# A change to a kernel

A Trainium2 kernel in raw Bass. Each change is traced through the code before it is run; then its result is given, and at the end why.

## The inputs

From the reference program:

~~~python
D_MODEL = 1024
BATCH = 1
SEQ = 256
DEPTH = 2
N_A_LAYERS = DEPTH // 2
N_B_LAYERS = DEPTH - N_A_LAYERS
PLE_DIM = 256
SSM_DIM = D_MODEL
SSM_GROUP_DIM = 16
SSM_GROUPS = SSM_DIM // SSM_GROUP_DIM
SSM_STATE = 64
SSM_CHUNK = 128
N_HEADS = 8
HEAD_DIM = 64
Q_BLOCK = 128
REL_BUCKETS = 32
REL_MAX_EXACT = REL_BUCKETS // 2
REL_MAX_DIST = 128
D_FF = 2816
CONV_WIDTH = 3
NEG_INF = -1e30
EPS = 1e-6
A_HEADS = 8
A_KV_HEADS = 2
A_WIDTH = A_HEADS * HEAD_DIM
A_KV_WIDTH = A_KV_HEADS * HEAD_DIM
IDX_HEADS = 4
IDX_DIM = 64
IDX_SCALE = (IDX_HEADS * IDX_DIM) ** -0.5
TOPK_MAX = 256
POOL_WINDOWS = (2, 4, 8, 16)
POOL_GROUP = 128
POOL_WIDTH = POOL_GROUP * len(POOL_WINDOWS)
EVEN_MIX_WIDTH = A_WIDTH + POOL_WIDTH
EVEN_IN_COLS = A_WIDTH + 2 * A_KV_WIDTH + IDX_HEADS * IDX_DIM + IDX_DIM + IDX_HEADS + POOL_WIDTH
C_HEADS = 16
C_WIDTH = C_HEADS * HEAD_DIM
D_FF_2 = -(-8 * D_MODEL // (3 * 256)) * 256
N_EVEN = (DEPTH + 1) // 2
N_ODD = DEPTH // 2
def setup_inputs(seed=0):
    out = dict(first_inputs(seed))
    for name, value in second_inputs(seed + 1).items():
        if name != "x":
            out[name + "_2"] = value
    return out
def setup_inputs(seed=0):
    import zlib
    import numpy as np
    out = dict(_drawn_inputs(seed))
    spreads = {}
    factors = {'ssm_norm': 3.835,
     'ssm_lambda_re': 8.0,
     'lambda_q1': 3.418,
     'lambda_k1': 4.62,
     'lambda_q2': 2.94,
     'lambda_k2': 4.326,
     'ple_norm': 3.691,
     'ev_q_norm_g_2': 8.0,
     'ev_k_norm_g_2': 8.0}
    for name, (base, spread) in spreads.items():
        noise = np.random.default_rng([zlib.crc32(name.encode()), seed]).standard_normal(out[name].shape)
        drawn = base * np.exp(spread * noise) if base else spread * noise
        out[name] = __import__('jax').numpy.asarray(drawn.astype(out[name].dtype))
    for name, factor in factors.items():
        out[name] = (out[name] * factor).astype(out[name].dtype)
    return out
~~~

## The kernel

This version passes the check below. Parts that the changes do not touch are left out, as marked.

~~~python
import math
from contextlib import ExitStack
import numpy as np
import concourse.bass as bass
from concourse import mybir
P = 128
D = 1024
T = 256
KT = D // P
TT = T // P
FF = 2816
STEPS = FF // (2 * P)
# ... lines 13 to 26 left out
QUAD = 32
# ... lines 28 to 43 left out
for _name, _n in [("gain", len(GAINS) * KT), ("conv", 2 * 22 * 8), ("dskip", KT), ("qk", 2),
                  ("subln", 1), ("evqk", 2), ("lam", 4), ("pscale", 4), ("ones", P),
# ... lines 46 to 63 left out
        self.sem, self.n, self.i, self.per = sem, 0, None, 0
# ... lines 65 to 71 left out
class Counts:
# ... lines 73 to 78 left out
    def up(self, ins, name):
        c = self.of(name)
        c.n += 1
        ins.then_inc(c.sem, 1)
    def up_and_wait(self, ins, name):
        self.up(ins, name)
        self.eng.wait_ge(self.of(name).sem, self.of(name).value())
# ... lines 86 to 89 left out
    def wait(self, name, k=1):
        c = self.of(name)
        c.n += k
        self.eng.wait_ge(c.sem, c.value())
# ... lines 94 to 100 left out
def program(nc, a, out):
# ... lines 102 to 104 left out
    with ctx:
# ... lines 106 to 113 left out
        sq = sb("sq", [P, KT, T])
        par = sb("par", [P, N_COLS])
        rstd = sb("rstd", [P, T])
        tok = sb("tok", [P, 4])
# ... lines 118 to 126 left out
        up = [ctx.enter_context(nc.psum_tensor(f"up{i}", [P, 2, T], f32)) for i in range(2)]
        side = ctx.enter_context(nc.psum_tensor("side", [P, 2, 512], f32))
        aux = [side[:, i] for i in range(2)]
        eps, neg_lam, sub_g, lam_e = little[:, 0:1], little[:, 1:2], little[:, 2:3], little[:, 3:5]
# ... lines 131 to 133 left out
        ident, ones = pcol("ident"), pcol("ones")
# ... lines 135 to 137 left out
        def sem(name):
            if name not in sems:
                sems[name] = ctx.enter_context(nc.semaphore(name))
            return sems[name]
# ... lines 142 to 172 left out
        s_ab = s_in[:, 0].rearrange("p k (a b) -> p k a b", b=32)
# ... lines 174 to 181 left out
        (d_k, d_q, d_v, d_bias, d_tmp, d_sq, d_l, d_a, d_at, d_st, d_half) = carve(
            (KT, T), (KT, T), (TT, D), (HEADS, T), (3, 2 * T), (2, 2 * T), (2, 2 * T), (2, T),
            (2, 2 * T), (64,), (P,))
        at = KT * T * 2 + TT * D + HEADS * T + 12 * T + 8 * T + 64 + P
# ... lines 186 to 200 left out
        (k_k, k_q, k_v, k_mask, k_tri, k_z, k_t, k_b, k_a, k_out) = carve(
            (KT, T), (KT, T), (TT, D), (384,), (P,), (3, 768), (2, 768), (2, 768), (2, 768), (2, T))
# ... lines 203 to 223 left out
            load(RING - 1, slice(RING - 1, RING))
            def steady(first, turns):
                with sp.Fori(0, turns) as i:
                    for r in range(RING):
                        sp.wait_ge(sem("w_ready"), i * RING + (first - RING + r + 1))
                        load(r, bass.ds(i * RING + (first + r), 1))
            def listed(first, end):
                for s in range(first, end):
                    sp.wait_ge(sem("w_ready"), s - RING + 1)
                    load(s % RING, slice(streamed(s), streamed(s) + 1))
            first = START["qkv"] // RING * RING
            after = first + 3 * RING
            steady(RING, first // RING - 1)
            listed(first, after)
            steady(after, (N_SLOTS - after) // RING)
            listed(N_SLOTS // RING * RING, N_SLOTS)
            c = Counts(sp, sem)
            for m in range(KT):
                c.wait("x_ready", 8 * 9 + 1 if m == 0 else 1)
                sp.dma_start(out[m], x[:, m]).then_inc(dma["outd"], 16)
            sp.wait_ge(dma["outd"], 16 * KT)
        @block.gpsimd
        def _(pool):
            c = Counts(pool, sem)
            def low_part(s, k=0):
                c.wait("w_hi_ready")
                r, b = (s + k) % RING, (s + k) % SPLIT
                for q in range(QUARTERS):
                    cols = slice(q * 2048 // QUARTERS, (q + 1) * 2048 // QUARTERS)
                    ins = nc.gpsimd.tensor_tensor(w_lo[:, b, cols], ring[:, r, cols], w_hi[:, b, cols].bitcast(f32),
# ... lines 254 to 260 stand in the diff
                z, m = s_z[:, n % 2], s_m[:, n % 2]
                c.wait("s5_prod", 2)
                if n:
                    c.wait("s5_p", 3)
                c.up(nc.gpsimd.tensor_tensor(z[:, 0], z[:, 0], m[:, 1], ALU.add), "s5_sum")
                c.up(nc.gpsimd.tensor_tensor(z[:, 1], m[:, 0], z[:, 1], ALU.subtract), "s5_sum")
            first = START["glu"] + 2
            c.wait("w_hi_ready", first - START["glu"])
            c.wait("w_ready", first)
            low_part(first)
            borders = {START[f] + 2: u for f, u in (("ffn0", "ffn0"), ("ple0", "ple0"), ("kvq", "kv"), ("ffn1", "ffn1"),
                                                    ("ple1", "ple1"), ("evin", "even"), ("ffn2", "ffn2"),
                                                    ("qkv", "odd"), ("ffn3", "ffn3"))}
            def low_parts(first, end):
                cuts = [first] + [s for s in sorted(borders) if first < s < end] + [end]
                for a, b in zip(cuts, cuts[1:]):
                    if a in borders:
                        pool.wait_ge(sem("lo_ready"), KT * (UNIT[borders[a]] + 1))
                    steady(a, b)
            def steady(first, end):
                if end - first < 2 * RING:
                    for s in range(first, end):
                        low_part(s)
                    return
                turns = (end - first) // RING
                with pool.Fori(0, turns) as i:
                    c.enter(i, w_hi_ready=RING, w_ready=RING)
                    for k in range(RING):
                        low_part(first, k)
                    c.leave(turns)
                for s in range(first + turns * RING, end):
# ... lines 292 to 295 left out
            for g in range(4):
                wdt = 2 ** g
                c.up_and_wait(nc.gpsimd.tensor_tensor(dst[:, g:, 16:], src[:, g:, 16:], src[:, g:, 16 - wdt:16 + T - wdt],
                                                      ALU.add), "pool_step")
                src, dst = dst, e_pa if g % 2 == 0 else e_pb
            pool.wait_ge(dma["causal"], 48)
            for g in range(4):
                c.up(nc.gpsimd.tensor_tensor(e_cnt[:, g], e_cnt[:, g], (e_pa if g % 2 else e_pb)[:, g, 16:], ALU.mult),
                     "pool_step")
            pool.wait_ge(sem("pool_step"), c.of("pool_step").value())
            c.up(nc.gpsimd.tensor_tensor(e_cnt, e_cnt, e_u[:, :, 16:], ALU.subtract), "pooled")
            low_parts(START["evout"] + SPLIT, N_SLOTS)
        @block.scalar
        def _(act):
            c = Counts(act, sem)
            A = nc.scalar.activation
            ahead = [START["glu"]]
            def high_part(s, i=None):
                dyn = 0 if i is None else i
                act.wait_ge(ring_full[s % RING], dyn * 16 + 16 * (s // RING + 1))
                if s >= START["glu"] + SPLIT:
                    act.wait_ge(sem("mm_done"), dyn * RING + (s - SPLIT + 1))
                c.up(A(w_hi[:, s % SPLIT], ring[:, s % RING], ACT.Copy), "w_hi_ready")
            def high_parts_to(s):
                while ahead[0] <= min(s, N_SLOTS - 1):
                    high_part(ahead[0])
                    ahead[0] += 1
            def new_operand(name, squares=True):
                for m in range(KT):
                    c.up(A(hi(name)[:, m], x[:, m], ACT.Copy, scale=gain(name, m)), "hi_ready")
                    if squares:
                        c.up(A(sq[:, m], x[:, m], ACT.Square), "sq_ready")
            def from_psum(name, m, src, buf, scale=1.0):
                b = buf[:, m % 2]
                if m >= 2:
# ... lines 331 to 342 stand in the diff
                    c.up(A(tok[:, 2:4], aux[0][:, 0:2], ACT.Copy), "rstd_tok")
            act.dma_start(s_prep, a["s5_par"]).then_inc(dma["s5_par"], 16)
            act.dma_start(s_tmat, a["tmat"]).then_inc(dma["s5_t"], 16)
            act.wait_ge(dma["s5_par"], 16)
            w = s_small
            c.up(A(w[:, 0], s_prep[:, 2], ACT.Exp), "dt")
            c.wait("s5_mu")
            c.up(A(w[:, 8], w[:, 1], ACT.Exp), "mag")
            c.up(A(batch_order(w[:, 9]), pair_order(w[:, 1]), ACT.Exp, scale=2.0), "mag")
            c.wait("s5_turn")
            c.up(A(w[:, 6], w[:, 4], ACT.Sin, scale=TWO_PI), "s5_sc")
            c.up(A(w[:, 7], w[:, 4], ACT.Sin, scale=TWO_PI / 2), "s5_sc")
            act.wait_ge(dma["par"], 16)
            def s5_tables(g):
                q = slice(8 * g, 8 * g + 8)
                c.wait("s5_frac")
                c.up_and_wait(A(s_cs[:, q], s_sn[:, q], ACT.Sin, scale=TWO_PI / 2), "s5_sin")
                c.up(A(s_sn[:, q], s_sn[:, q], ACT.Sin, scale=-TWO_PI if g > 1 else TWO_PI), "s5_sin")
                c.up_and_wait(A(s_cs[:, q], s_cs[:, q], ACT.Square), "s5_sin")
                c.up(A(s_cs[:, q], s_cs[:, q], ACT.Copy, scale=-2.0, bias=1.0), "s5_tables")
            def decay(n):
                if n:
                    c.wait("s5_scan", 2)
                src = w[:, 9, 4 * n:4 * n + 4].unsqueeze(2).broadcast_to([P, 4, P - 1])
                c.up(A(s_r[:, :, 1:P], src, ACT.Copy), "s5_r")
            def s5_turns(g):
                for q in range(8 * g, 8 * g + 8):
                    c.up(A(s_cs[:, q], s_tmat, ACT.Copy, scale=w[:, 5, q:q + 1]), "s5_u")
                act.wait_ge(sem("s5_u"), c.of("s5_u").value())
                q = slice(8 * g, 8 * g + 8)
                c.up(A(s_sn[:, q], s_cs[:, q], ACT.Copy, bias=ROUND), "s5_round")
            c.wait("s5_bt_ps", 2)
            b_ps = [acc[:, 2 * r:2 * r + 2].rearrange("p a (b c) -> p (a b) c", c=32) for r in range(2)]
            for r in range(2):
                for h in range(2):
                    part, cols = own(b_ps[r], h)
                    c.up(A(own(s_bn, h)[0][:, r], part[:, :, cols], ACT.Copy, scale=1.0 - 2.0 * r), "s5_bn")
            act.wait_ge(dma["x"], 16)
            for m in range(KT):
                c.up(A(ssm_x[:, m], x[:, m], ACT.Copy, scale=gain("ssm", m)), "ssm_ready")
            act.wait_ge(dma["s5_c"], 16)
            for h in range(2):
                part, cols = own(s_craw, h)
                c.up(A(own(s_cn, h)[0], part[:, :, :, cols], ACT.Copy), "s5_cn")
            for r in range(2):
                c.up(A(s_bt[:, r], b_ps[r], ACT.Copy, scale=1.0 - 2.0 * r), "s5_bt")
            for m in range(KT):
# ... lines 390 to 396 stand in the diff
                c.wait("s5_ab_ps")
                c.up(A(s_in[:, 0, r], acc[:, 2 * r:2 * r + 2].rearrange("p a b -> p (a b)"), ACT.Copy), "s5_ab_sb")
            act.wait_ge(dma["s5_t"], 16)
            act.wait_ge(sem("s5_zero"), 2)
            decay(0)
            s5_tables(1)
            c.wait("k0_ps")
            for q in range(4):
                r = slice(32 * q, 32 * q + 32)
                c.up(A(s_k0[r, :, r], side[r, 0, 0:T].rearrange("p (m c) -> p m c", c=32), ACT.Copy), "k0_sb")
            act.wait_ge(sem("s5_cm"), 8)
            s5_turns(2)
            decay(1)
            s5_turns(3)
            decay(2)
            s5_tables(2)
            high_parts_to(START["glu"])
            decay(3)
            s5_tables(3)
            def s5_act(m):
                c.wait("s5_ysum")
                b = s_y[:, m % 2]
                c.up_and_wait(A(b, b, ACT.Gelu_apprx_tanh), "act_step")
                c.up(A(hi("s5")[:, m], b, ACT.Copy), "hi_ready")
            s5_act(0)
            for n in range(4, KT):
                decay(n)
                s5_act(n - 3)
            act.wait_ge(sem("s5_p"), 3 * KT)
            s5_act(KT - 3)
            high_parts_to(START["glu"] + 1)
# ... lines 428 to 430 left out
            def operand_tile(name, m):
                c.wait("x_ready")
                c.up(A(hi(name)[:, m], x[:, m], ACT.Copy, scale=gain(name, m)), "hi_ready")
                c.up(A(sq[:, m], x[:, m], ACT.Square), "sq_ready")
# ... lines 435 to 442 left out
            def ffn(l, end):
                S = START[f"ffn{l}"]
                def tile(parity, part):
# ... lines 446 to 448 left out
                    c.up(A(opnd[1][:, 0, 2 * parity + part], h_ps, ACT.Copy), "h_hi")
# ... lines 450 to 458 left out
                rms()
# ... lines 460 to 474 left out
            def pe_operand(l):
                act.wait_ge(dma[f"pe{l}"], 16)
                for k in range(2):
                    c.up(A(opnd[1][:, 0, 6 + k], f_pe[:, k], ACT.Copy), "pe_hi")
            def ple(l, ends):
                S = START[f"ple{l}"]
                high_parts_to(S + 3)
                rms()
# ... lines 483 to 495 left out
            def head_norms(n, count, raw, sqb, sq_r, first, banks):
                if n < count:
# ... lines 498 to 500 left out
                    c.up_and_wait(A(sqb[:, n % 2], raw[:, n % 3], ACT.Square), "act_step")
                    if n:
                        act.wait_ge(sem("hn_ssq"), first + n)
                    c.up(A(sq_r[:, 0], sqb[:, n % 2], ACT.Copy), "hn_sq")
                if 1 <= n <= count:
# ... lines 506 to 509 left out
                    c.up_and_wait(A(b, banks[(n - 1) % 2], ACT.Ln, scale=1.0 / HD, bias=eps), "hn_ln")
                    c.up(A(b, b, ACT.Exp, scale=-0.5), "hn_rstd")
            def softmax_exp(n, lbuf, st):
# ... lines 513 to 515 left out
                for e in range(2):
                    L = lbuf[:, b].rearrange("p (c k) -> p c k", c=2)[:, e, 0:nk]
                    c.up(A(L, L, ACT.Exp, bias=st[:, 40 + 2 * b + e:41 + 2 * b + e],
                           accum_out=st[:, 44 + 2 * b + e:45 + 2 * b + e]), "exps")
            def attn_copy(n, at, per):
# ... lines 521 to 523 left out
                for j in range(per):
                    t = (n // 2) % 2
                    dst = at[:, per * t + j].rearrange("p (k q) -> p k q", k=2)[:, 0:nk, (n % 2) * P:(n % 2) * P + P]
                    c.up(A(dst, src[:, j, 0:nk], ACT.Copy), "at_sb")
# ... lines 528 to 536 left out
            rms(True)
# ... lines 538 to 541 left out
            c.up(A(d_half_r, d_half, ACT.Copy), "half_r")
            for n in range(8):
# ... lines 544 to 547 left out
                head_norms(n, 8, d_tmp, d_sq, d_sq_r, 0, [aux[0], aux[1]])
            high_parts_to(S + 14)
            for n in range(2 * HEADS + 10):
                if n % 2 and 7 <= n < 2 * HEADS + 7:
                    h = (n - 7) // 2
                    c.wait("pv")
                    c.up(A(sq[:, h], aux[h % 2][:, 0:T], ACT.Copy), "o_raw")
                    c.up(A(d_q[:, h], aux[h % 2][:, 0:T], ACT.Square), "o_sq")
                if n % 2 and 9 <= n < 2 * HEADS + 9:
                    h = (n - 9) // 2
                    c.wait("o_ssq")
                    c.up_and_wait(A(d_q[:, h], aux[h % 2][:, T:2 * T], ACT.Ln, scale=1.0 / P, bias=eps), "o_ln")
                    c.up(A(d_q[:, h], d_q[:, h], ACT.Exp, scale=-0.5), "o_rstd")
                if n % 2 and n >= 11:
                    c.wait("o_norm")
                    c.up(A(hi("diff")[:, (n - 11) // 2], sq[:, (n - 11) // 2], ACT.Copy, scale=sub_g), "hi_ready")
# ... lines 564 to 567 left out
                if n == 0:
                    head_norms(8, 8, d_tmp, d_sq, d_sq_r, 0, [aux[0], aux[1]])
# ... lines 570 to 581 left out
            rms(True)
            e_relu = e_at.rearrange("p a b -> p (a b)").rearrange("p (q h k) -> p q h k", q=2, h=4)
            for n in range(3 + 1):
# ... lines 585 to 589 left out
                if n == 0:
                    act.wait_ge(dma["halves"], 32)
                    c.up(A(e_half_r, e_half, ACT.Copy), "half_r")
                head_norms(n, 3, e_tmp, e_sq, e_sq_r, 8, [aux[0], aux[1]])
            high_parts_to(S + 9)
            for n in range(8 + 5):
# ... lines 596 to 599 left out
                if n >= 6 and n % 2 == 0:
                    c.wait("pv")
                    h = n // 2 - 3
                    from_psum("mixed", h, aux[h % 2][:, 0:T], e_out)
# ... lines 604 to 613 left out
            rms(True)
            for t in range(STICK_HALVES):
# ... lines 616 to 619 left out
                    c.wait("log_a")
                    if p >= 2:
                        c.wait("stick_pv")
                    c.up(A(k_a[:, p % 2], k_z[:, p % 3], ACT.Exp), "a_sb")
                p = stick_pair(t - 1)
                if p is not None:
                    c.wait("z_abs")
                    b = k_t[:, p % 2]
                    c.up_and_wait(A(b, b, ACT.Exp, scale=-1.0), "act_step")
                    c.up(A(b, b, ACT.Ln, bias=1.0), "log1p")
                p = stick_pair(t - 4)
                if p is not None:
                    act.wait_ge(sem("stick_pv"), p + 1)
                    from_psum("stick", p, aux[p % 2][:, 0:T], k_out)
            residual("ffn3", START["out"])
            ffn(3, None)
        @block.vector
        def _(dve):
            c = Counts(dve, sem)
            V = nc.vector
            def step(ins):
                c.up_and_wait(ins, "dve_step")
            def low_tile(name, m):
                c.wait("hi_ready")
                c.up(V.scalar_tensor_tensor(lo(name)[:, m], x[:, m], gain(name, m), hi(name)[:, m].bitcast(f32),
                                            ALU.mult, ALU.subtract), "lo_ready")
            def low_of(name, m, buf):
                c.wait("hi_ready")
                c.up(V.tensor_tensor(lo(name)[:, m], buf[:, m % 2], hi(name)[:, m].bitcast(f32), ALU.subtract),
                     "lo_ready")
            def over_rms(dst, u):
# ... lines 651 to 656 stand in the diff
            def also(ins):
                c.up(ins, "dve_step")
            dve.wait_ge(dma["s5_par"], 16)
            c.wait("dt")
            c.up_and_wait(TTo(w[:, 1], lr, w[:, 0], ALU.mult), "s5_mu")
            also(TTo(w[:, 2], li, w[:, 0], ALU.mult))
            step(TTo(w[:, 17], lr, lr, ALU.mult))
            also(V.tensor_scalar(w[:, 2], w[:, 2], 1.0 / (2.0 * math.pi), None, ALU.mult))
            step(TTo(w[:, 18], li, li, ALU.mult))
            also(V.tensor_scalar(w[:, 3], w[:, 2], ROUND, -ROUND, ALU.add, ALU.add))
            step(TTo(w[:, 17], w[:, 17], w[:, 18], ALU.add))
            step(TTo(w[:, 4], w[:, 2], w[:, 3], ALU.subtract))
            c.tell("s5_turn")
            also(V.tensor_scalar(w[:, 2], w[:, 4], 2.0, None, ALU.mult))
            step(V.reciprocal(w[:, 17], w[:, 17]))
            step(V.tensor_scalar(w[:, 3], w[:, 2], ROUND, -ROUND, ALU.add, ALU.add))
            step(TTo(batch_order(w[:, 5]), pair_order(w[:, 2]), pair_order(w[:, 3]), ALU.subtract))
            dve.wait_ge(dma["par"], 16)
            step(TTo(tok[:, 0:2], pcol("lam")[:, 0:2], pcol("lam")[:, 2:4], ALU.mult))
            c.up(V.tensor_scalar(sub_g, pcol("subln"), 1.0 - LAM_INIT, None, ALU.mult), "lam_prod")
            def w_low(s):
                c.wait("w_hi_ready")
                c.up(TTo(w_lo[:, s % SPLIT], ring[:, s % RING], w_hi[:, s % SPLIT].bitcast(f32), ALU.subtract), "w_ready")
            def evacuate(s):
                dve.wait_ge(sem("mm_done"), START["w_in"] + s + 1)
                dst = sq[:, 2 * s:2 * s + 2].rearrange("p a (s j) -> p a s j", s=2)
                src = up[s % 2][:].rearrange("p a (j s) -> p a s j", s=2)
                r = by_parity(rstd[:]).unsqueeze(1).broadcast_to([P, 2, 2, P])
                c.up_and_wait(TTo(dst, src, r, ALU.mult), "up_free")
                c.tell("w_ready")
            def complex_product(dst0, dst1, src, f0, f1, op0, op1, name):
# ... lines 688 to 695 left out
                dve.wait_ge(sem(name), c.of(name).value())
            def turns(g):
                q = slice(8 * g, 8 * g + 8)
                step(TTo(s_cs[:, q], s_tmat.unsqueeze(1).broadcast_to([P, 8, P]),
                         w[:, 5, q].unsqueeze(2).broadcast_to([P, 8, P]), ALU.mult))
                step(V.tensor_scalar(s_sn[:, q], s_cs[:, q], ROUND, -ROUND, ALU.add, ALU.add))
                step(TTo(s_sn[:, q], s_cs[:, q], s_sn[:, q], ALU.subtract))
                c.tell("s5_frac")
            def less_whole(g):
                q = slice(8 * g, 8 * g + 8)
                c.wait("s5_round")
                c.up(STT(s_sn[:, q], s_sn[:, q], -ROUND, s_cs[:, q], ALU.add, ALU.subtract), "s5_frac")
            c.wait("mag", 2)
            c.wait("s5_sc", 2)
            step(TTo(w[:, 16], w[:, 7], w[:, 7], ALU.mult))
            also(V.tensor_scalar(w[:, 16], w[:, 16], -2.0, 1.0, ALU.mult, ALU.add))
            step(TTo(w[:, 11], w[:, 6], w[:, 8], ALU.mult))
            also(TTo(w[:, 10], w[:, 16], w[:, 8], ALU.mult))
            step(TTo(w[:, 19], w[:, 11], li, ALU.mult))
            also(STT(w[:, 18], w[:, 10], -1.0, lr, ALU.add, ALU.mult))
            step(TTo(w[:, 2], w[:, 11], lr, ALU.mult))
            also(TTo(w[:, 18], w[:, 18], w[:, 19], ALU.add))
            step(STT(w[:, 3], w[:, 10], -1.0, li, ALU.add, ALU.mult))
            also(TTo(w[:, 12], w[:, 18], w[:, 17], ALU.mult))
            step(TTo(w[:, 2], w[:, 2], w[:, 3], ALU.subtract))
            also(TTo(w[:, 18], w[:, 12], w[:, 10], ALU.mult))
            step(TTo(w[:, 13], w[:, 2], w[:, 17], ALU.mult))
            also(TTo(w[:, 2], w[:, 12], w[:, 11], ALU.mult))
            also(TTo(w[:, 19], w[:, 13], w[:, 11], ALU.mult))
            step(TTo(w[:, 3], w[:, 13], w[:, 10], ALU.mult))
            also(TTo(w[:, 14], w[:, 18], w[:, 19], ALU.subtract))
# ... lines 727 to 733 stand in the diff
            complex_product(s5_cm[:, 0, 0], s5_cm[:, 1, 0], s_cn, 12, 13, ALU.subtract, ALU.add, "s5_cm")
            complex_product(s5_cm[:, 0, 1], s5_cm[:, 1, 1], s_cn, 14, 15, ALU.subtract, ALU.add, "s5_cm")
            c.wait("rstd")
            evacuate(0)
            turns(1)
            def both(table, n):
                return table[:, 4 * n:4 * n + 4].unsqueeze(1).broadcast_to([P, 2, 4, P])
            def s5_products(n):
                if n % 2 == 0:
                    c.wait("s5_tables")
                c.wait("s5_bu")
                if n >= 2:
                    dve.wait_ge(sem("s5_p"), 3 * (n - 1))
                b = n % 2
                bu = acc[:, 2 * b:2 * b + 2].rearrange("p e (i k t) -> p k (e i) t", i=2, k=2)
                cs, sn = (both(t, n) for t in (s_cs, s_sn))
                c.up(TTo(s_z[:, b], cs, bu, ALU.mult), "s5_prod")
                c.up(TTo(s_m[:, b], sn, bu, ALU.mult), "s5_prod")
            def s5_scan(n):
                if n < KT - 1:
                    c.wait("s5_sum", 2)
                else:
                    z, m = s_z[:, n % 2], s_m[:, n % 2]
                    also(TTo(z[:, 0], z[:, 0], m[:, 1], ALU.add))
                    step(TTo(z[:, 1], m[:, 0], z[:, 1], ALU.subtract))
                c.wait("s5_r")
                for k in range(2):
                    z = flat(s_z[:, n % 2, k])
                    ins = V.tensor_tensor_scan(z, flat(s_r), z, 0.0, ALU.mult, ALU.add)
                    c.up(ins, "s5_scan")
                dve.wait_ge(sem("s5_scan"), 2 * n + 2)
# ... lines 765 to 774 left out
            def s5_output(m):
# ... lines 776 to 778 left out
                c.up(STT(by_parity(s_y[:, m % 2]), sq[:, m].rearrange("p (s j) -> p s j", s=2), pcol("dskip", m, 1),
# ... lines 780 to 810 left out
            for m in range(KT):
# ... lines 812 to 814 left out
                c.up_and_wait(V.tensor_tensor(x[:, m], x[:, m], f_h[:, 0], ALU.add), "x_ready")
                low_tile("ffn0", m)
            def ffn(l, end):
# ... lines 818 to 822 left out
                c.wait("rstd")
                def tile(s, k, u, i, n, parity, part):
                    dve.wait_ge(sem("mm_done"), s + k + 1 if i is None else i * 6 + (s + k + 1))
                    if conv:
                        over_rms(f_u[:, 0:2, 2:258], u)
                        for t, o in ((0, gate_ps), (1, val_ps)):
# ... lines 829 to 838 left out
                            if t == 0:
                                c.up_and_wait(ins, "g_ready")
# ... lines 841 to 846 left out
                    c.up_and_wait(V.tensor_tensor(h_ps, f_gg[:, 0], val_ps, ALU.mult), "h_raw")
                    hh, hl = opnd[1][:, 0, 2 * parity + part], opnd[1][:, 1, 2 * parity + part]
                    c.wait("h_hi")
                    c.up_and_wait(V.tensor_tensor(hl, h_ps, hh.bitcast(f32), ALU.subtract), "h_ready")
# ... lines 851 to 862 left out
                for m in range(KT):
                    if m % 2 == 0:
                        c.wait("acc_bank") if m < KT - 2 else dve.wait_ge(sem("mm_done"), S + 33)
                    c.up_and_wait(V.tensor_tensor(x[:, m], x[:, m], acc[:, m // 2, (m % 2) * T:(m % 2) * T + T],
# ... lines 867 to 876 left out
            def ple(l, ends):
                S = START[f"ple{l}"]
                u0 = BANK[f"ple{l}"]
                c.wait("rstd")
                for g in range(4):
# ... lines 882 to 888 left out
                    for e in range(2):
                        m = 2 * g + e
                        c.up_and_wait(V.tensor_tensor(x[:, m], x[:, m], f_c[:, b + e], ALU.add), "x_ready")
# ... lines 892 to 897 left out
            def residual(name, S, u0):
                for g in range(4):
                    dve.wait_ge(sem("mm_done"), S + g + 1)
                    for e in range(2):
                        m = 2 * g + e
                        c.up_and_wait(V.tensor_tensor(x[:, m], x[:, m], up[(u0 + g) % 2][:, e], ALU.add), "x_ready")
# ... lines 904 to 906 left out
            def values(s, u, dst, n):
                dve.wait_ge(sem("mm_done"), s + 1)
                for t in range(TT):
                    step(V.tensor_scalar(dst[:, t], up[u][:, t, 0:n], tok[:, 2 + t:3 + t], None, ALU.mult))
# ... lines 911 to 917 left out
            def softmax_head(n, lbuf, st, bias):
# ... lines 919 to 923 left out
                c.up_and_wait(V.scalar_tensor_tensor(L, S2, HD ** -0.5, bias.unsqueeze(1).broadcast_to([P, 2, nk]),
# ... lines 925 to 949 left out
            for g in range(4):
                values(S + g, (u0 + g) % 2, d_v[:, :, g * 256:(g + 1) * 256], 256)
                c.tell("up_free")
                if g == 1:
                    c.wait("bias_ps")
                    c.up(V.tensor_copy(d_row, aux[0][0:HEADS, 0:384]), "bias_sb")
            c.wait("rstd")
            def diff_normed(n):
                c.wait("hn_rstd")
                dst = (d_k if n % 2 == 0 else d_q)[:, 2 * (n // 2):2 * (n // 2) + 2]
                c.up_and_wait(V.scalar_tensor_tensor(dst, d_tmp[:, n % 3].rearrange("p (a t) -> p a t", a=2),
# ... lines 961 to 971 left out
            for n in range(2 * HEADS + 10):
                if n < 2 * HEADS:
                    h = n // 2
                    bias = d_bias[:, h, 0:T] if n % 2 else d_bias[:, h, P:T]
                    softmax_head(n, d_l, d_st, bias)
# ... lines 977 to 980 left out
                if n % 2 == 0 and 10 <= n < 2 * HEADS + 10:
# ... lines 982 to 984 left out
                    c.up(V.tensor_tensor(sq[:, h], sq[:, h], d_q[:, h], ALU.mult), "o_norm")
                if n % 2 and n >= 11:
# ... lines 987 to 989 left out
                    c.up(V.scalar_tensor_tensor(lo("diff")[:, h], sq[:, h], sub_g, hi("diff")[:, h].bitcast(f32),
# ... lines 991 to 999 left out
            for t in range(TT):
                step(V.tensor_scalar(e_v[:, t], up[u0 % 2][:, t, 0:P], tok[:, 2 + t:3 + t], None, ALU.mult))
                step(V.tensor_scalar(e_w[:, t], up[u0 % 2][:, t, P:P + 4], tok[:, 2 + t:3 + t], 1.0 / 16,
                                     ALU.mult, ALU.mult))
            c.tell("up_free")
            c.wait("rstd")
            def even_normed(n):
# ... lines 1007 to 1009 left out
                if n == 0:
                    c.up_and_wait(V.scalar_tensor_tensor(e_k, src[:, 0], pcol("evqk", 0, 1), bc[:, 0],
                                                         ALU.mult, ALU.mult), "qk_ready")
                else:
                    c.up_and_wait(V.scalar_tensor_tensor(e_q[:, 2 * n - 2:2 * n], src, pcol("evqk", 1, 1), bc,
# ... lines 1015 to 1069 left out
            c.wait("rstd")
# ... lines 1071 to 1081 left out
            for t in range(STICK_HALVES):
# ... lines 1083 to 1095 left out
                if p is not None:
# ... lines 1097 to 1099 left out
                    c.up_and_wait(V.scalar_tensor_tensor(heads(k_z[:, p % 3]), acc[:, 0:2, 0:384], HD ** -0.5, mask,
# ... lines 1101 to 1111 left out
        def _(pe):
            c = Counts(pe, sem)
            MM = nc.tensor.matmul
# ... lines 1115 to 1123 left out
            def three(o, l_hi, l_lo, r_hi, r_lo, start, stop):
                MM(o, l_hi, r_hi, start=start, stop=False, skip_group_check=True)
                MM(o, l_lo, r_hi, start=False, stop=False, skip_group_check=True)
                return MM(o, l_hi, r_lo, start=False, stop=stop, skip_group_check=True)
            def square_sums(h):
                c.wait("sq_ready", KT // 2)
                for q in range(4):
                    ins = MM(aux[1][QUAD * q:QUAD * q + QUAD, 0:T], ones[:, 0:QUAD], sq[:, 4 * h + q],
                             start=(h == 0), stop=(h == 1), tile_position=(0, QUAD * q), skip_group_check=True)
                if h:
                    c.up(ins, "ssq")
            def all_sums():
                c.wait("ssq_sb")
                c.up(MM(aux[1][:, 0:T], ones, rstd[:], start=True, stop=True, skip_group_check=True), "ssq_all")
            def token_rstd(norms):
                c.wait("rstd", norms)
                for t in range(TT):
                    ins = MM(aux[0][:, t:t + 1], rstd[:, t * P:(t + 1) * P], ident[:, 0:1],
                             start=(t == 0), stop=(t == TT - 1), skip_group_check=True)
                c.up(ins, "tok_ps")
            def between(k, fold, tokens):
                if fold and k == 0:
                    all_sums()
                if tokens and k == 3:
                    token_rstd(tokens)
            def up_slot(name, s, i=None, fresh=False, sums=False, fold=False, tokens=0):
# ... lines 1150 to 1152 left out
                for k in range(KT):
# ... lines 1154 to 1160 left out
                    if sums and k == KT // 2 - 1:
                        square_sums(0)
                    between(k, fold, tokens)
                c.up(ins, "mm_done")
                if sums:
                    square_sums(1)
# ... lines 1167 to 1181 left out
            def token_slot(name, s, fresh=False, fold=False, tokens=0):
                slot_ready(s)
                o = bank()
                b = s % SPLIT
                for k in range(KT):
                    if fresh:
                        c.wait("hi_ready")
                        c.wait("lo_ready")
                    for t in range(TT):
                        w = slice(2 * k * P, (2 * k + 2) * P)
                        q = slice(t * P, (t + 1) * P)
                        ins = three(o[:, t], hi(name)[:, k, q], lo(name)[:, k, q], w_hi[:, b, w], w_lo[:, b, w],
                                    k == 0 and t == 0, k == KT - 1)
                    if fresh and k == KT // 2 - 1:
                        square_sums(0)
                    between(k, fold, tokens)
                c.up(ins, "mm_done")
                if fresh:
                    square_sums(1)
            def down_slot(s, ops, first, last, i=None, each=False, added=None):
                slot_ready(s, i)
                b = s % SPLIT
                for m in range(KT):
                    if added is not None and m % 2 == 0:
                        pe.wait_ge(sem("x_ready"), added + m + 2)
                    for k in range(2):
                        w = slice((8 * k + m) * P, (8 * k + m + 1) * P)
                        ins = three(acc[:, m // 2, (m % 2) * T:(m % 2) * T + T], w_hi[:, b, w], w_lo[:, b, w],
                                    opnd[1][:, 0, ops + k], opnd[1][:, 1, ops + k],
                                    first and k == 0 and m % 2 == 0, last and k == 1)
                    if each and m % 2 and m < KT - 1:
# ... lines 1213 to 1220 stand in the diff
                    if fresh:
                        c.wait("ssm_ready")
                    for m in range(2):
                        ins = MM(o[:, m], ring[:, s, (2 * k + m) * P:(2 * k + m + 1) * P], ssm_x[:, k],
                                 start=(k == 0 and m == 0), stop=(k == KT - 1), skip_group_check=True)
                if ks[-1] == KT - 1:
                    c.up(ins, "mm_done")
            def whole_bank(s):
                pe.wait_ge(ring_full[s], 16)
                return bank()
            front, rest = range(KT // 2), range(KT // 2, KT)
            def s5_transposed(src, name):
                for r in range(2):
                    for m in range(KT):
                        o = acc[:, 2 * r + m // 4, (m % 4) * P:(m % 4) * P + P]
                        ins = nc.tensor.transpose(o, src(r, m), ident)
# ... lines 1237 to 1250 stand in the diff
                for m in range(KT):
                    for r in range(2):
                        for q in range(4):
                            ins = MM(side[32 * q:32 * q + 32, 0, 32 * m:32 * m + 32], s_bt[:, r, 4 * m + q],
                                     s5_cm[:, r, 0, 4 * m + q], start=(r == 0), stop=(r == 1),
                                     tile_position=(0, 32 * q), skip_group_check=True)
                c.up(ins, "k0_ps")
            def s5_in(n):
                M, b = n // 2, n % 2
                if b == 0:
                    c.wait("up_free")
                if n >= 2:
                    c.wait("s5_prod", 2)
                for s in range(2):
                    for i in range(2):
                        for r in range(2):
                            for e in range(2):
                                q, m = 2 * b + e, 2 * M + i
                                rows = slice(32 * q, 32 * q + 32)
                                at = (2 * i + r) * P
                                ins = MM(acc[:, q, at:at + P], s_in[rows, s, r, m * P:(m + 1) * P],
                                         sq[rows, m, s * P:(s + 1) * P], start=(s == 0 and i == 0 and r == 0),
                                         stop=(s == 1), skip_group_check=True)
                c.up(ins, "s5_bu")
            def s5_out(n):
                M, b = n // 2, n % 2
                def bank(i):
                    return side[:, M % 2, i * T:i * T + T]
                if b == 0:
                    if M >= 2:
                        c.wait("s5_ysum", 2)
                    for i in range(2):
                        MM(bank(i)[:, 0:P], s_k0[:, 2 * M + i], sq[:, 2 * M + i, 0:P], start=(i == 0), stop=False,
                           skip_group_check=True)
                for k, v in enumerate((s_pc[:, n % 2, 0], s_pc[:, n % 2, 1], s_ps[:, n % 2, 0], s_ps[:, n % 2, 1])):
# ... lines 1286 to 1288 left out
                    for i in range(2):
                        for odd in range(2):
                            for e in range(2):
# ... lines 1292 to 1295 left out
                                ins = MM(o, s5_cm[:, r, 1 - odd, pair], rhs, start=False, stop=(k == 3),
                                         tile_position=(0, 32 * q), skip_group_check=True)
# ... lines 1298 to 1365 left out
            def head_stats(n, sq_r, half_r, banks):
# ... lines 1367 to 1370 left out
                MM(banks[n % 2], half_r, sq_r[:, 0], start=True, stop=False, skip_group_check=True)
                c.up(MM(banks[n % 2], half_r, sq_r[:, 1], start=False, stop=True, skip_group_check=True), "hn_ssq")
# ... lines 1373 to 1383 left out
            def head_values(h, o, v, at, rows):
                MM(o[:, 0:T], v[:, 0], at[:, 0:T], start=True, stop=False, skip_group_check=True)
                return MM(o[:, P:T], v[:, 1], at[:, T + P:2 * T], start=False, stop=True, skip_group_check=True)
# ... lines 1387 to 1391 left out
            token_slot("kv", S + 1, fold=True, tokens=4)
            pe.wait_ge(dma["bias_oh"], 16)
            c.wait("rstd_tok")
            c.up(MM(aux[0][0:HEADS, 0:384], d_oh[:, 384:384 + HEADS], d_oh[:, 0:384], start=True, stop=True), "bias_ps")
# ... lines 1396 to 1400 left out
            def diff_scores(n):
# ... lines 1402 to 1404 left out
                for e in range(2):
                    r = slice(HD * e, HD * e + HD)
                    ins = MM(acc[:, 2 * (n % 2) + e, 0:P * (qb + 1)], d_q[r, h, qb * P:(qb + 1) * P],
                             d_k[r, h, 0:P * (qb + 1)], start=True, stop=True)
                c.up(ins, "scores")
            for n in range(8 + 1):
# ... lines 1411 to 1416 left out
                if n >= 1:
                    head_stats(n - 1, d_sq_r, d_half_r, [aux[0], aux[1]])
            def diff_values(h):
# ... lines 1420 to 1422 left out
                ins = head_values(h, aux[h % 2], d_v[:, :, h * P:(h + 1) * P], d_at[:, h % 2], P)
                c.up(ins, "pv")
            for n in range(2 * HEADS + 7):
# ... lines 1426 to 1438 left out
                if n % 2 == 0 and n >= 8:
                    h = n // 2 - 4
                    c.wait("o_sq")
                    c.up(MM(aux[h % 2][:, T:2 * T], ones, d_q[:, h], start=True, stop=True), "o_ssq")
# ... lines 1443 to 1454 left out
            banks = [aux[0], aux[1]]
            up_slot("even", S + 1, fold=True, tokens=3)
# ... lines 1457 to 1459 left out
            def index_scores(qb):
                c.wait("idx_relu" if qb else "idx_ready")
                for h in range(4):
                    r = slice(HD * (h % 2), HD * (h % 2) + HD)
                    ins = MM(acc[:, h, 0:P * (qb + 1)],
# ... lines 1465 to 1479 left out
            def even_scores(n):
# ... lines 1481 to 1483 left out
                for e in range(2):
                    r = slice(HD * e, HD * e + HD)
                    ins = MM(acc[:, 2 * (n % 2) + e, 0:P * (qb + 1)], e_q[r, h, qb * P:(qb + 1) * P],
# ... lines 1487 to 1489 left out
            for n in range(8 + 4):
# ... lines 1491 to 1498 left out
                if n >= 5 and n % 2:
# ... lines 1500 to 1503 left out
                    for e in range(2):
                        v = aux[h % 2][HD * e:HD * e + HD]
                        at = e_at[:, 2 * (h % 2) + e]
                        MM(v[:, 0:T], e_v[:, 0, HD * e:HD * e + HD], at[:, 0:T], start=True, stop=False,
                           tile_position=(0, HD * e), skip_group_check=True)
                        ins = MM(v[:, P:T], e_v[:, 1, HD * e:HD * e + HD], at[:, T + P:2 * T], start=False, stop=True,
                                 tile_position=(0, HD * e), skip_group_check=True)
                    c.up(ins, "pv")
                if n == 9:
                    c.wait("scores_read", 2)
                    c.wait("pooled")
                    for m in range(4):
                        c.up(MM(acc[:, m, 0:T], e_pw[:, m], e_cnt[:, m], start=True, stop=True), "pool_ps")
# ... lines 1517 to 1523 left out
            def stick_half(i, half, o):
# ... lines 1525 to 1543 left out
                if i == 0:
                    square_sums(half)
            def stick_logits(p):
# ... lines 1547 to 1549 left out
                for q in range(2):
                    for e in range(2):
                        r = slice(HD * e, HD * e + HD)
                        ins = MM(acc[:, e, q * T:T + q * P], k_k[r, p, q * P:q * P + P], k_q[r, p, q * P:T],
                                 start=True, stop=True, skip_group_check=True)
                c.up(ins, "z_ps")
            def stick_remain(p):
# ... lines 1557 to 1559 left out
                for e in range(2):
                    o, b = acc[:, 2 + e], k_b[:, p % 2, 384 * e:384 * e + 384]
                    MM(o[:, 0:T], k_tri, b[:, 0:T], start=True, stop=False, skip_group_check=True)
                    MM(o[:, P:T], ones, b[:, T:T + P], start=False, stop=False, skip_group_check=True)
                    ins = MM(o[:, T:T + P], k_tri, b[:, T:T + P], start=False, stop=True, skip_group_check=True)
                c.up(ins, "remain")
            def stick_values(p):
# ... lines 1567 to 1570 left out
                for q in range(2):
                    for e in range(2):
                        h, r = 2 * p + e, HD * e
                        ins = MM(aux[p % 2][r:r + HD, q * P:T], k_v[:, q, h * HD:(h + 1) * HD],
                                 k_a[:, p % 2, 384 * e + q * T:384 * e + T + q * P], start=(q == 0), stop=(q == 1),
                                 tile_position=(0, r), skip_group_check=True)
# ... lines 1577 to 1610 left out
def _down(rows):
    return rows.reshape(2, P, D).transpose(1, 0, 2).reshape(P, 2048)
# ... lines 1613 to 1621 left out
def _stream(i):
    s = [_up(c) for c in _pieces(i["ssm_w_in"][0])]
    glu = i["ssm_w_glu"][0]
    s += [_up(glu[:, m * P:(m + 1) * P], glu[:, D + m * P:D + (m + 1) * P]) for m in range(KT)]
# ... lines 1626 to 1635 left out
    s += [_up(c) for c in _pieces(kv[:, D:])] + qk(kv[:, :D], wq)
# ... lines 1637 to 1647 left out
    s += [_up(c) for c in _pieces(w[:, 2 * D:])] + qk(w[:, D:2 * D], w[:, :D])
# ... lines 1649 to 1663 left out
def _layout(i):
# ... lines 1665 to 1679 left out
    a["par"] = np.concatenate([
        _features(gains).reshape(P, -1), cw, _features(i["ssm_d"][0]), col(i["k_norm"]), col(i["q_norm"][0]),
        i["subln"][0][:, None], col(i["ev_k_norm_g_2"][0]), col(i["ev_q_norm_g_2"][0]), lam,
        i["ev_pool_scale_2"][0].reshape(4, P).T, np.ones((P, P), f), np.eye(P, dtype=f)], axis=1)
# ... lines 1684 to 1702 left out
    a["halves"] = np.kron(np.eye(2), np.ones((HD, HD))).astype(f)
# ... lines 1704 to 1708 left out
def kernel(**inputs):
# ... lines 1710 to 1721 left out
    return r.results[0]["out_x"].reshape(D, T).T.reshape(1, T, D)
~~~

## The check

Each version is built for the chip and then run in the instruction-level simulator with its race detector on. The run must end, and the outputs must be finite and agree with the reference within bounds. A version can fail by a data race, a semaphore race, a deadlock, NaN or inf, wrong values, a read of memory that it has not written, or a refusal by the build. The simulator fills memory that was never written with NaN and refuses most reads of bytes that still belong to an earlier tile.

## Change 1, to the kernel above

~~~diff
--- before.py
+++ after.py
@@ -254,7 +254,6 @@
                                                   ALU.subtract)
                 c.up(ins, "w_ready")
             c.up(nc.gpsimd.memset(s5_cm[:], 0.0), "s5_clear")
-            c.up(nc.gpsimd.memset(s_ab, 0.0), "s5_clear")
             c.up(nc.gpsimd.memset(s_k0, 0.0), "s5_zero")
             c.up(nc.gpsimd.memset(s_r[:, :, 0:1], 0.0), "s5_zero")
             for n in range(KT - 1):
@@ -331,12 +330,14 @@
                     act.wait_ge(sem("lo_ready"), KT * UNIT[name] + m - 1)
                 c.up_and_wait(A(b, src, ACT.Copy, scale=scale), "act_step")
                 c.up(A(hi(name)[:, m], b, ACT.Copy), "hi_ready")
-            def rms(tokens=False):
+            def rms(tokens=False, folded=True):
                 nc.scalar.preload_act_table_set("natural_log_exp_and_others")
                 c.wait("ssq")
-                c.up(A(rstd[:], aux[1][:, 0:T], ACT.Copy), "ssq_sb")
-                c.wait("ssq_all")
-                c.up_and_wait(A(rstd[:], aux[1][:, 0:T], ACT.Ln, scale=1.0 / (QUAD * D), bias=eps), "act_step")
+                if folded:
+                    c.up(A(rstd[:], aux[1][:, 0:T], ACT.Copy), "ssq_sb")
+                    c.wait("ssq_all")
+                c.up_and_wait(A(rstd[:], aux[1][:, 0:T], ACT.Ln, scale=1.0 / ((QUAD if folded else 1) * D), bias=eps),
+                              "act_step")
                 c.up(A(rstd[:], rstd[:], ACT.Exp, scale=-0.5), "rstd")
                 if tokens:
                     c.wait("tok_ps")
@@ -390,7 +391,7 @@
                 c.up(A(sq[:, m], x[:, m], ACT.Square), "sq_ready")
             s5_tables(0)
             c.wait("eps")
-            rms()
+            rms(folded=False)
             c.wait("lam_sum")
             c.up(A(lam_e, aux[0][:, T:T + 2], ACT.Exp), "lam_exp")
             for r in range(2):
@@ -651,6 +652,7 @@
                 c.up_and_wait(V.tensor_tensor(dst, up[u][:], rstd[:].unsqueeze(1).broadcast_to([P, 2, T]), ALU.mult),
                               "up_free")
             c.up(V.memset(eps, EPS), "eps")
+            c.up(V.memset(s_ab, 0.0), "s5_ab_clear")
             w = s_small
             lr, li = s_prep[:, 0], s_prep[:, 1]
             TTo, STT = V.tensor_tensor, V.scalar_tensor_tensor
@@ -727,7 +729,8 @@
             step(TTo(w[:, 15], w[:, 2], w[:, 3], ALU.add))
             dve.wait_ge(dma["s5_t"], 16)
             turns(0)
-            c.wait("s5_clear", 2)
+            dve.wait_ge(sem("s5_ab_clear"), 1)
+            c.wait("s5_clear")
             c.wait("s5_bn", 4)
             complex_product(s_ab[:, 0], s_ab[:, 1], s_bn, 10, 11, ALU.add, ALU.subtract, "s5_ab")
             c.wait("s5_cn", 2)
@@ -1213,8 +1216,6 @@
                         c.up(ins, "acc_bank")
                 return ins
             pe.wait_ge(dma["par"], 16)
-            c.wait("lam_prod")
-            c.up(MM(aux[0][:, T:T + 2], ones, tok[:, 0:2], start=True, stop=True), "lam_sum")
             S = START["w_in"]
             def whole_part(s, o, ks, fresh=False):
                 for k in ks:
@@ -1237,14 +1238,17 @@
                     c.up(ins, name)
             pe.wait_ge(dma["s5_mat"], 16)
             s5_transposed(lambda r, m: s_in[:, 1, r, m * P:(m + 1) * P], "s5_bt_ps")
+            c.wait("lam_prod")
+            c.up(MM(aux[0][:, T:T + 2], ones, tok[:, 0:2], start=True, stop=True), "lam_sum")
             o = whole_bank(S)
             whole_part(S, o, range(KT), fresh=True)
             c.wait("s5_ab", 4)
             c.wait("s5_bt", 2)
             s5_transposed(lambda r, m: s_ab[:, r, 4 * m:4 * m + 4].rearrange("p a b -> p (a b)"), "s5_ab_ps")
-            for h in range(2):
-                square_sums(h)
-            all_sums()
+            for m in range(KT):
+                c.wait("sq_ready")
+                ins = MM(aux[1][:, 0:T], ones, sq[:, m], start=(m == 0), stop=(m == KT - 1), skip_group_check=True)
+            c.up(ins, "ssq")
             def s5_k0():
                 c.wait("lam_exp")
                 c.wait("s5_cm", 4)
~~~

### Trace

1. The hunks, in order.
- Pool: drops `memset(s_ab, 0.0)`. `s5_clear` falls from two increments to one.
- ACT `rms`: gains `folded`. Unfolded skips the copy to `rstd`, the `ssq_sb` increment and the `ssq_all` wait, and uses Ln scale 1/D.
- ACT start: the first call becomes `rms(folded=False)`.
- DVE start: adds `V.memset(s_ab, 0.0)` with a new semaphore `s5_ab_clear`.
- DVE before the products: waits `s5_ab_clear` at 1 and `s5_clear` once.
- PE: the `lam_prod` wait and `lam_sum` matmul (bank `aux[0]`, columns 256 and 257) leave the start.
- PE: they reappear after the `s5_bt_ps` transposes. The first `square_sums` pair and `all_sums` become eight matmuls with full `ones` into `aux[1][:, 0:T]`.

2. The removed Pool memset. Who zeroes `s_ab` before the first read? `s_ab = s_in[:, 0].rearrange(...)`, and DVE now runs `c.up(V.memset(s_ab, 0.0), "s5_ab_clear")` as its second instruction. The next accessor is `complex_product(s_ab[:, 0], s_ab[:, 1], s_bn, ...)`, also DVE. The Trainium skill on the Vector engine says queue order alone does not make a same-engine read-after-write safe and that a semaphore does; here the pair is a write after a write. `dve.wait_ge(sem("s5_ab_clear"), 1)` stands between, so the write-after-write is ordered by completion.

3. Could the earlier DVE memset meet another writer of these bytes? ACT writes `s_in[:, 0, r]` only after `c.wait("s5_ab_ps")`. PE raises that after `c.wait("s5_ab", 4)`, which comes after the DVE products. The load of the matrices is not printed; PE uses `s_in[:, 1, ...]` after `dma["s5_mat"]`. The old Pool memset was preceded only by function definitions, with no wait, so it too could start at time zero. The DVE memset starts no earlier than that, so it opens no new window towards a DMA.

4. Is the operand legal on DVE? The target is SBUF, it is the view that the DVE products already write, and zero is the constant. The Vector engine has memset, and the start partition is 0. The access is 2 × 1024 elements per partition in place. No allocation grows.

5. `s5_clear` counts. The only increment left is `c.up(nc.gpsimd.memset(s5_cm[:], 0.0), "s5_clear")`, value 1. DVE's `c.wait("s5_clear")` adds k=1 and waits for 1. Before it was 2 and 2. No other printed line names it. The value 1 can be met only by the `s5_cm` memset, which is what the later `s5_cm` products need. `s5_zero` keeps its two Pool increments and ACT's wait for 2. Matched.

6. Semaphore identity of `s5_ab_clear`: `sem(name)` creates it on first use, one increment, one waiter, same engine. Nothing else can satisfy the wait.

7. `rms` counts. For every other call `folded` is True, so the body is the old one, and `QUAD if folded else 1` gives 32·D. At the first call ACT raises no `ssq_sb` and waits for no `ssq_all`. PE at that place drops `all_sums()`, which held `c.wait("ssq_sb")` and the `ssq_all` increment. Each side loses one on its own count, so at the second `rms` ACT raises `ssq_sb` to 1, PE waits for 1, PE raises `ssq_all` to 1, ACT waits for 1. They remain in step. `ssq` had one increment from `square_sums(1)`; now `c.up(ins, "ssq")` after the loop gives one.

8. `sq_ready`: the old pair waited 4 + 4. The new loop waits 1 for m=0, 4 at m=3, 8 at m=7. ACT supplies one per `c.up(A(sq[:, m], x[:, m], ACT.Square), "sq_ready")`. The total is 8 in both forms, so later counts stay aligned, and each matmul m waits for precisely the squares it reads, since ACT is FIFO and the increment is on the instruction.

9. The value. Matmul m contracts 128 partitions of `sq[:, m]` against `ones`, so every one of the 128 output rows holds the sum over the partitions. Over m=0..7 that is the sum over D=1024 features. Ln with scale 1/1024 and bias `eps`, then Exp with -0.5, gives the reciprocal root of mean square plus eps. In the folded form each quadrant's partial is repeated on 32 rows, the second sum counts it 32 times, and 1/(32·1024) undoes that. Same quantity, no factor lost.

10. Is the accumulation sound in PSUM? `start=(m == 0)` covers 128 partitions, so it clears the written bits of bank `aux[1]` in all four quadrants and overwrites. m=1..7 add and m=7 stops. No other PE write to this bank comes between. Output is 256 fp32, 1024 bytes, inside one 2 KiB bank. `ones` as a 128-wide stationary operand is already in `all_sums`, and `sq` as moving operand against `ones` is in `square_sums`, so the dtypes pair. `ones` comes from `par`, covered by `pe.wait_ge(dma["par"], 16)`.

11. Does ACT read `aux[1]` while PE writes it? `c.wait("ssq")` waits for the last matmul, and the Trainium skill on TensorE says matmuls complete in program order. The next PE write into that bank is `s5_out` with M=1, which needs scan results built on `s5_in`, which waits `up_free` from `evacuate`, which follows `c.wait("rstd")` on DVE. The Ln has finished through `up_and_wait` before the Exp that raises `rstd`. Ordered.

12. `rstd` no longer gets the copy first. Its first write is now Ln, then Exp in place after an `act_step` wait. No reader sees it before `rstd` rises.

13. The moved `lam_sum`. Could PE wait for ever on `lam_prod`? DVE reaches it after `s5_par`, `dt` and `dma["par"]`. `dt` is ACT's first activation, so no PE product is needed. ACT's `c.wait("s5_bt_ps", 2)` is now satisfied before PE meets `lam_prod`. No cycle.

14. Is the `lam_sum` result overwritten or collided with? Afterwards PE writes a bank from `bank()`, then `acc`, then `aux[1]`. The next writer of side bank 0 is `s5_k0`, after `c.wait("lam_exp")`. ACT reads `aux[0][:, T:T + 2]` after `c.wait("lam_sum")`; meanwhile PE cannot enter that bank. `tok[:, 0:2]` has no printed later write, since `rstd_tok` goes to columns 2:4.

15. The rest of the start-up chain. PE: transposes, `lam_sum`, `whole_part` (needs `ssm_ready`), `s5_ab`, `s5_bt`, second transposes, sums. ACT supplies `s5_bn`, `ssm_ready`, `s5_cn`, `s5_bt`, squares, `s5_tables(0)` (needs `s5_frac` from `turns(0)`), then waits `ssq`. DVE supplies `s5_frac` in `turns(0)` and `s5_ab` after its two clears and `s5_bn`. Each wait points to something issued earlier in its engine's list without needing the waiter. ACT's later `s5_ab_ps` was raised before `ssq`. It ends. Lines 1237 to 1250 are in the diff, while parts of `Counts` and `complex_product` are left out, but their use is unchanged.

16. Weighing. Counts, zeroing, scale and banks all close. The riskiest new access is ACT's direct Ln read of `aux[1]` after eight accumulating matmuls, closed by `c.up(ins, "ssq")` on the last matmul and `c.wait("ssq")`. Second is the DVE memset before the products, closed by the `s5_ab_clear` wait. The forecast is a pass.

Verdict before the run: it passes the check (chance of passing: 93 in 100).

### Result

The version passed the check. It also gave the right result on a Trainium2 chip.

## Why change 1 passed

A near version deadlocked:

~~~text
DeadlockException: Deadlock detected!
simulate(): machine quiescent with 12 timeline(s) still parked — deadlock:
  The program has branches, so an instruction said to be still to come may never run.
  Core 0: DVE is stuck at I-2587 (EventSemaphore, just before kernel.py:691): s5_ab_clear (Sem204) is 1 and must be >= 2. Everything found on this core that adds to it has run; DVE I-2520 (Memset, kernel.py:655) is the last in program order.
  Core 0: ACT is stuck at I-910 (Activation, kernel.py:339): ssq (Sem149) is 0 and must be >= 1. PE I-5387 (Matmult, kernel.py:1250) would add 1, but comes 24 instructions after I-5355, where PE is stuck; 9 more instructions would add to it.
[cut]
~~~

From that version to this one:

~~~diff
--- before.py
+++ after.py
@@ -730,5 +730,5 @@
             dve.wait_ge(dma["s5_t"], 16)
             turns(0)
-            c.wait("s5_ab_clear")
+            dve.wait_ge(sem("s5_ab_clear"), 1)
             c.wait("s5_clear")
             c.wait("s5_bn", 4)
~~~

The easiest place to break is the wait for the new memset. `def up` does `c.n += 1` and `def wait` does `c.n += k` on the same per-engine count, then waits for `c.value()`.

DVE itself issues `c.up(V.memset(s_ab, 0.0), "s5_ab_clear")`, so its count is already 1. The near version's `c.wait("s5_ab_clear")` would make it 2, while one memset adds to the semaphore. The message says exactly this: `s5_ab_clear (Sem204) is 1 and must be >= 2`, and the Memset I-2520 is the last instruction that adds to it. DVE parks before producing `s5_ab`; PE likely parks at `c.wait("s5_ab", 4)`, and ACT waits for `ssq`.

This version writes `dve.wait_ge(sem("s5_ab_clear"), 1)`, which states the value and leaves the count alone. `c.wait("s5_clear")` is safe, because Pool raises that one and DVE's own count starts at 0.

The rule comes from the code and the message. The other risk, the direct Ln on `aux[1]`, is held by `c.up(ins, "ssq")` on the last of eight matmuls and by the scale 1/D, which fits 128-wide `ones`.

The trace in hindsight. Steps 2 and 6 decided it: the wait for 1 meets one memset. Neither says that a helper wait on the engine that raised the semaphore would ask for 2; step 15 leaves `Counts` aside although `up` and `wait` are printed.
Step 3 is false: "preceded only by function definitions" overlooks `c.up(nc.gpsimd.memset(s5_cm[:], 0.0), "s5_clear")`, which stood before it on Pool. So "The DVE memset starts no earlier than that" does not follow either: only the small `eps` memset precedes it on DVE.
Step 3 leaves an unprinted load open and step 14 rests on the unprinted `bank()`. The simulator pass settles both there; the chip run gave the right result.

To carry over. When a memset moves onto the engine that also waits for it, check whether the wait helper adds to the same per-engine count that the increment helper raised, and compare the awaited value with the increments issued.
